# A change to a kernel

A Trainium2 kernel in raw Bass. Each change is traced through the code before it is run; then its result is given, and at the end why.

## The inputs

From the reference program:

~~~python
D_MODEL = 1024
BATCH = 1
SEQ = 1024
DEPTH = 2
HEAD_DIM = 64
A_HEADS = 4
A_QK = 2 * HEAD_DIM
A_V = 2 * HEAD_DIM
A_WIDTH = A_HEADS * A_V
B_HEADS = 8
B_DIM = HEAD_DIM
B_WIDTH = B_HEADS * B_DIM
DILATED_BRANCHES = ((128, 1), (512, 4), (2048, 16))
ATTN_BLOCK = 128
EVEN_IN = 2 * A_HEADS * A_QK + A_WIDTH + 3 * B_WIDTH
C_HEADS = 4
C_DK = D_MODEL // 2 // C_HEADS
C_DV = D_MODEL // C_HEADS
C_GATE_RANK = 16
C_TAU = 16.0
C_CHUNK = 64
ODD_IN = 2 * C_HEADS * C_DK + 2 * C_HEADS * C_DV + C_GATE_RANK
FFN_HIDDEN = -(-8 * D_MODEL // (3 * 256)) * 256
N_EVEN = (DEPTH + 1) // 2
N_ODD = DEPTH // 2
EPS = 1e-6
kernel_name = "hybrid_diffattn_dilated_gla_block"
f32 = jnp.float32
_drawn_inputs = setup_inputs
def setup_inputs(seed: int = 0) -> dict:
    key = jax.random.key(seed)
    ks = jax.random.split(key, 20)
    def w(k, shape, fan_in, gain=1.0):
        return jax.random.normal(k, shape, f32) * (gain * fan_in ** -0.5)
    return {
        "x": jax.random.normal(ks[0], (BATCH, SEQ, D_MODEL), f32),
        "c": jax.random.normal(ks[1], (BATCH, D_MODEL), f32),
        "ada_w": w(ks[2], (DEPTH, D_MODEL, 6 * D_MODEL), D_MODEL, 0.5),
        "ada_b": 0.01 * jax.random.normal(ks[3], (DEPTH, 6 * D_MODEL), f32),
        "norm_g": 1.0 + 0.02 * jax.random.normal(ks[4], (DEPTH, 4, D_MODEL), f32),
        "ev_w_in": w(ks[5], (N_EVEN, D_MODEL, EVEN_IN), D_MODEL),
        "ev_lambda": 0.1 * jax.random.normal(ks[6], (N_EVEN, 4, HEAD_DIM), f32),
        "ev_subln_g": 1.0 + 0.02 * jax.random.normal(ks[7], (N_EVEN, A_V), f32),
        "ev_w_out": w(ks[8], (N_EVEN, A_WIDTH + B_WIDTH, D_MODEL), A_WIDTH + B_WIDTH),
        "od_w_in": w(ks[9], (N_ODD, D_MODEL, ODD_IN), D_MODEL),
        "od_w_g2": w(ks[10], (N_ODD, C_GATE_RANK, C_HEADS * C_DK), C_GATE_RANK),
        "od_b_g2": 0.1 * jax.random.normal(ks[11], (N_ODD, C_HEADS * C_DK), f32),
        "od_head_g": 1.0 + 0.02 * jax.random.normal(ks[12], (N_ODD, C_DV), f32),
        "od_w_out": w(ks[13], (N_ODD, C_HEADS * C_DV, D_MODEL), C_HEADS * C_DV),
        "ffn_w_gate": w(ks[14], (DEPTH, D_MODEL, FFN_HIDDEN), D_MODEL),
        "ffn_w_up": w(ks[15], (DEPTH, D_MODEL, FFN_HIDDEN), D_MODEL),
        "ffn_w_down": w(ks[16], (DEPTH, FFN_HIDDEN, D_MODEL), FFN_HIDDEN),
    }
def setup_inputs(seed=0):
    import zlib
    import numpy as np
    out = dict(_drawn_inputs(seed))
    spreads = {}
    factors = {}
    for name, (base, spread) in spreads.items():
        noise = np.random.default_rng([zlib.crc32(name.encode()), seed]).standard_normal(out[name].shape)
        drawn = base * np.exp(spread * noise) if base else spread * noise
        out[name] = __import__('jax').numpy.asarray(drawn.astype(out[name].dtype))
    for name, factor in factors.items():
        out[name] = (out[name] * factor).astype(out[name].dtype)
    return out
~~~

## The kernel

This version passes the check below. Parts that the changes do not touch are left out, as marked.

~~~python
from contextlib import ExitStack
import math
import numpy as np
import concourse.bass as bass
from concourse import mybir
D = 1024
S = 1024
P = 128
KB = D // P
HALF = S // 2
A_HEADS, B_HEADS, HEAD_DIM = 4, 8, 64
C_HEADS, C_DK, C_DV, C_RANK, C_TAU = 4, 128, 256, 16, 16.0
FFN = 2816
FB = FFN // P
NIN = [24, 25]
EPS = 1e-6
SCORE_SCALE = HEAD_DIM ** -0.5
# ... lines 18 to 25 left out
USE_IN, USE_OUT, USE_FFN = [0, 0], [0, 0], [0, 0]
USE_OUT[0] = NIN[0]
USE_FFN[0] = USE_OUT[0] + 2 * KB
USE_IN[1] = USE_FFN[0] + 2 * FFN_UNITS
USE_OUT[1] = USE_IN[1] + 2 * NIN[1]
# ... lines 31 to 36 left out
def trunk_kernel(nc, xT, cT, weights, ada_w, ada_bT, norm_gT, lam_p, subln_g, w_g2, b_g2, head_g,
# ... lines 38 to 41 left out
    with ctx:
        def sb(name, shape, dt=f32):
            return ctx.enter_context(nc.sbuf_tensor(name, shape, dt))
        def sem(name):
            return ctx.enter_context(nc.semaphore(name))
# ... lines 47 to 54 left out
        h_hi = sb("h_hi", [P, KB, HALF], f32r)
        h_lo = sb("h_lo", [P, KB, HALF], f32r)
        w_raw = sb("w_raw", [P, 2, 1024])
        w_hi = sb("w_hi", [P, 2, 1024], f32r)
        w_lo = sb("w_lo", [P, 2, 1024], f32r)
# ... lines 60 to 69 left out
        ones = sb("ones", [P, P])
# ... lines 71 to 74 left out
        ada_b = sb("ada_b", [P, 96])
        mod = sb("mod", [P, 96])
# ... lines 77 to 79 left out
        ps = ctx.enter_context(nc.psum_tensor("ps", [P, 4096], f32))
        def bank(b, n=512):
            return ps[:, b * 512:b * 512 + n]
# ... lines 83 to 97 left out
        hh, hl = [h_hi, h1_hi], [h_lo, h1_lo]
# ... lines 99 to 105 left out
        bias = arena[:, 14336:16384].rearrange("p (c k) -> p c k", c=2)
# ... lines 107 to 110 left out
        acc_one = rinv[:, 0:2, :].rearrange("p c t -> p (c t)")
# ... lines 112 to 114 left out
        pr = [pr_flat[:, t:t + 2048].rearrange("p (c k) -> p c k", c=2) for t in (0, 2048)]
# ... lines 116 to 130 left out
        mx, nmx, rs = small[:, 0:16], small[:, 16:32], small[:, 32:48]
# ... lines 132 to 143 left out
        hi_done, lo_done = sem("w_hi_done"), sem("w_lo_done")
        unit_used = sem("unit_used")
# ... lines 146 to 153 left out
        ada_used, acc_done, ada_mm, mod_done = sem("ada_used"), sem("ada_summed"), sem("ada_mm"), sem("mod_done")
# ... lines 155 to 158 left out
        ch_done, qk_hi, qk_lo, v_out = sem("chunk_done"), sem("qk_high"), sem("qk_low"), sem("v_copied")
        y_hi, y_stored, y_full = sem("y_high"), sem("y_stored"), sem("y_loaded")
        s_done = [sem("scores0"), sem("scores1")]
        s_read = [sem("scores_read0"), sem("scores_read1")]
        nm_done, exp_done, w_done = sem("neg_max"), sem("exp_done"), sem("weights_done")
        ta_done, ta_free = sem("turned_a"), sem("turned_a_read")
        td_done, td_free = sem("turned_d"), sem("turned_d_read")
        pv_done, o_done = sem("pv_done"), sem("o_read")
# ... lines 167 to 174 left out
        waited = sem("wait_carried")
# ... lines 176 to 204 left out
        LANE = [8, 14]
# ... lines 206 to 215 left out
        def lane_count(kind, n, lane):
            return 1 + sum(g[1] == lane for m in range(n) for g in lanes(kind, m))
        def events(b, t):
            return LANE[0] * min(b, 4) + LANE[1] * max(b - 4, 0) + t
        def chunk_of(c):
            if c < 6:
                return ((0, 0), (1, 0), (0, 1), (1, 1), (2, 0), (2, 1))[c]
            return c // 2, c % 2
        def last_chunk(u):
            return (2, 3, 5)[u] if u < 3 else 2 * u + 1
        def chunk_bank(c):
# ... lines 227 to 232 stand in the diff
        def _(sp):
            sp.sem_inc(st_done, 16)
            sp.dma_start(cs[:, :], cT).then_inc(s_const, 16)
            sp.dma_start(ada_b[:, :], ada_bT).then_inc(s_const, 16)
# ... lines 237 to 254 left out
            def unit(pack, use, s):
                sp.wait_ge(lo_done, use + 1)
                src = weights[pack] if isinstance(pack, int) else weights[bass.ds(pack, 1)].rearrange("u p n -> (u p) n")
                sp.dma_start(w_raw[:, s, :], src).then_inc(raw_full[s], 16)
# ... lines 259 to 262 left out
            def project(half):
                use, n_ada = in_base(1, half), [12, 4][half]
# ... lines 265 to 293 left out
            def attention():
                raw(0)
                raw(1)
                sp.wait_ge(mod_done, 1)
# ... lines 298 to 336 left out
            def gated():
                sp.wait_ge(st_done, 16 * 2 * PAIRS_IN + 16)
                sp.wait_ge(hl_done, 8 * (h_job(1, 0, 1) + 1))
                sp.wait_ge(mod_done, 9)
# ... lines 341 to 352 left out
            for layer in range(2):
# ... lines 354 to 363 left out
                for half in range(2):
                    use = ffn_base(layer, half)
# ... lines 366 to 374 left out
        def _(pool):
            pool.sem_inc(lo_done, 2)
            def lo(use, s):
                pool.wait_ge(hi_done, use + 1)
                pool.tensor_tensor(w_lo[:, s, :], w_raw[:, s, :], w_hi[:, s, :].bitcast(f32),
                                   ALU.subtract).then_inc(lo_done, 1)
# ... lines 381 to 389 left out
            with pool.Fori(0, USE_OUT[1] // 2) as i:
# ... lines 391 to 395 left out
            with pool.Fori(USE_OUT[1] // 2, (USE_FFN[1] + 2 * FFN_UNITS) // 2) as i:
                for s in range(2):
                    lo(2 * i + s, s)
        @block.tensor
# ... lines 400 to 406 stand in the diff
                    if job is not None:
                        pe.wait_ge(hl_done, KB * job + k + 1)
                    if y_new and k == 0:
                        pe.wait_ge(y_full, 64)
                    if y_new and k == HEADS - 1:
# ... lines 412 to 430 stand in the diff
                        if down_before is not None:
                            pe.wait_ge((dn_ev0, dn_ev1)[s], 4 * down_before + j + 1)
                        pe.wait_ge((free0, free1)[s], tiles + 2 * i + j)
                        unit(use + 4 * i + 2 * j + s, (use + s) % 2, 2 * j + s, job if j == s == 0 else None)
            def pairs(layer, phase, half, use, tiles, n, job):
                post, pre = hosted(layer, phase, half)
                if phase == "out":
                    for i in range(PAIRS_OUT):
                        for s in range(2):
                            pe.wait_ge((free0, free1)[s], tiles + i)
                            if layer == 0:
                                unit(use + 2 * i + s, (use + s) % 2, 2 * (i % 2) + s, None, hh[half], hl[half],
                                     y_new=half == i == s == 0)
                            else:
                                unit(use + 2 * i + s, (use + s) % 2, 2 * (i % 2) + s, job if i == s == 0 else None)
# ... lines 446 to 450 left out
                two_pairs(use, tiles, 0, job, {("in", 1, 0): 1, ("ffn", 0, 1): 0, ("ffn", 1, 1): 2}.get((phase, layer, half)))
# ... lines 452 to 454 left out
                if pre:
                    two_pairs(use, tiles, 1, None)
# ... lines 457 to 461 left out
            def mean(layer, kind, half):
                n = stat_job(layer, kind, half)
                if n < 2:
                    pe.wait_ge(sq_done, n + 1)
                    for k in range(KB):
                        mm = pe.matmul(bank((7, 5)[n]), mean_w[:, :], (y3, sq1)[n][:, k, :], start=k == 0, stop=k == KB - 1)
                    mm.then_inc(mean_done, 1)
# ... lines 469 to 473 left out
            def ada_turn(n, groups, acc=ada_acc):
                pe.wait_ge(acc_done, n + 1)
                if n:
                    pe.wait_ge(mod_done, n)
                for g in range(groups):
                    for m in range(KB):
                        mm = pe.matmul(bank(6)[:, g * 8 + m:g * 8 + m + 1], acc[:, g, m * P:(m + 1) * P],
                                       ones[:, 0:1], start=True, stop=True)
                mm.then_inc(ada_mm, 1)
            def turn_v(b, group):
                pe.wait_ge(v_out, 2 * b + 2)
                for lane in range(2):
                    pe.wait_ge((ta_free, td_free)[lane], group)
                    for n in range(4):
                        m = 4 * lane + n
                        mm = pe.transpose(bank(4 + lane)[:, n * P:(n + 1) * P], v_sb[:, m * P:(m + 1) * P], ident[:, :])
                    mm.then_inc((ta_done, td_done)[lane], 1)
            def scores(n, b, slot):
                pe.wait_ge(s_read[0], 8 * b + n + 1)
                pe.wait_ge(s_read[1], 8 * b + n + 1)
                if n == 0:
                    pe.wait_ge(qk_lo, 4 * b + 4)
                W = 256 * ((n + 2) // 2)
                for k0 in range(0, W, 512):
                    w = min(512, W - k0)
                    for term, (q, k) in enumerate(((q_high, k_high), (q_low, k_high), (q_high, k_low))):
                        for c in range(2):
                            rows = slice(64 * c, 64 * c + 64)
                            mm = pe.matmul(ps[:, c * 1024 + k0:c * 1024 + k0 + w],
                                           q[slot][rows, n * P:(n + 1) * P], k[slot][rows, k0:k0 + w],
                                           start=term == 0, stop=term == 2)
                            if term == 2 and k0 + w == W:
                                mm.then_inc(s_done[c], 1)
            def attention_block(kind, b, slot, last=False):
                before = lambda t: events(b, t)
                def turn_weights(n, part=0):
                    count = [lane_count(kind, n, lane) + part for lane in range(2)]
                    if kind == 0:
                        pe.wait_ge(w_done, 8 * b + n + 1 + 1)
                    for c, lane, k0, m in lanes(kind, n):
                        if kind == 1 and k0 != 4 * part:
                            continue
                        if kind == 1:
                            pe.wait_ge(exp_done, 16 * b + 2 * n + c + 1 + 1)
                        pe.wait_ge((ta_free, td_free)[lane], before(count[lane]) + 1)
                        for i in range(m):
                            mm = pe.transpose(bank(4 + lane)[:, i * P:(i + 1) * P],
                                              pr[n % 2][:, c, (k0 + i) * P:(k0 + i + 1) * P], ident[:, :])
                        mm.then_inc((ta_done, td_done)[lane], 1)
                        count[lane] += 1
                def weigh(n):
                    pe.wait_ge(ta_free, before(lane_count(kind, n + 1, 0)) + 1)
                    pe.wait_ge(td_free, before(lane_count(kind, n + 1, 1)) + 1)
                    pe.wait_ge(o_done, 8 * b + n + 1)
                    if n == 0 and b:
                        pe.wait_ge(mod_done, min(b, 6) + 1)
                    for c in range(1 if kind == 0 else 2):
                        for kb in range(n + 1):
                            mm = pe.matmul(bank(6)[:, c * P:(c + 1) * P], wT[n % 2][c][:, kb, :],
                                           v_tok[:, kb, :], start=kb == 0, stop=kb == n)
                    mm.then_inc(pv_done, 1)
                def turn_out():
                    if kind == 0:
                        pe.wait_ge(o_ready, b + 1)
# ... lines 538 to 579 stand in the diff
                pe.wait_ge(free0, T_OUT[1] + 1)
                pe.wait_ge(free1, T_OUT[1] + 1)
                pe.wait_ge(glr_done, 2)
                pe.wait_ge(mod_done, 9)
                with pe.Fori(0, C_HEADS) as h:
                    pe.wait_ge(g_w, 32 * h + 32)
                    pe.wait_ge(g_yt, 4 * h + 1)
                    for n in range(2):
                        mm = pe.matmul(bank(n), wg2[:, :], glr[:, n * 512:(n + 1) * 512], start=True, stop=True)
                    mm.then_inc(g_z, 1)
# ... lines 590 to 592 left out
                    for n in range(4):
                        for i in range(2):
                            for b in range(2):
                                m = 2 * n + i
                                mm = pe.transpose(bank(4 + n)[:, i * 256 + b * P:i * 256 + (b + 1) * P],
                                                  gvr[:, b, m * P:(m + 1) * P], ident[:, :])
                        mm.then_inc(g_vt, 1)
                    pe.wait_ge(g_zread, 2 * h + 2)
                    for j in range(LEVELS + 1):
                        pe.wait_ge(g_x, 8 * h + j + 1)
                        pe.wait_ge(g_pred, 16 * h + 2 * max(0, j - 1) + 1)
                        for n in range(8):
                            t = slice(n * P, (n + 1) * P)
                            a, b = (gx[:, (j - 1) % 2, t], gx[:, (j - 1) % 2, t]) if j else (gk[:, t], gq[:, t])
                            mm = pe.matmul(bank(2 * (j % 2) + n // 4)[:, (n % 4) * P:(n % 4 + 1) * P], a, b,
                                           start=True, stop=True)
                        mm.then_inc(g_s, 1)
                        if j == 1:
                            pe.wait_ge(g_qk_done, 2 * h + 2)
                            for n in range(2):
                                pe.wait_ge(g_vtr, 4 * h + 4)
                                for i in range(4):
                                    m = 4 * n + i
                                    mm = pe.transpose(bank(4 + n)[:, i * P:(i + 1) * P], ke[:, m * P:(m + 1) * P], ident[:, :])
                                mm.then_inc(g_kt, 1)
                    pe.wait_ge(g_pred, 16 * h + 16 + 1)
                    pe.wait_ge(g_ktr, 2 * h + 2)
                    for n in range(8):
# ... lines 621 to 628 left out
                        mm = pe.matmul(bank(4 + n % 2)[:, 0:C_DV], attnT[:, n, :], gv_tok[:, n, :], start=True, stop=n == 0)
                        if n:
                            pe.wait_ge(g_st, 8 * h + n + 1)
                            mm = pe.matmul(bank(4 + n % 2)[:, 0:C_DV], qe[:, t], state, start=False, stop=True)
                        mm.then_inc(g_o, 1)
                    for b in range(2):
                        for n in range(2):
                            pe.wait_ge(g_on, 2 * h + n + 1)
                            for i in range(4):
                                mm = pe.transpose(bank(2 * b + n)[:, i * P:(i + 1) * P],
                                                  go[:, 4 * n + i, b * P:(b + 1) * P], ident[:, :])
                            mm.then_inc(g_ot, 1)
                pe.wait_ge(g_yt, 4 * C_HEADS + 1)
            def down(layer, half):
                use, d = ffn_base(layer, half) + 2 * FB, dn_idx(layer, half)
# ... lines 644 to 647 left out
                def row(i, s, first, last):
                    u = use + 2 * i + s
                    slot = (use + s) % 2
# ... lines 651 to 659 left out
                    for m in range(KB):
                        mm = pe.matmul(bank(m), w_lo[:, slot, cols[m]], a_hi[:, s, :], start=False, stop=last)
# ... lines 662 to 674 left out
            for layer in range(2):
                if layer == 0:
                    attention()
                else:
                    for half in range(2):
                        use = in_base(1, half)
# ... lines 681 to 696 left out
        def _(a):
            for count in (free0, exp_done, ta_free, o_done, g_or):
                a.sem_inc(count, 1)
            def hi_at(base, i, s):
                slot = (base + s) % 2
                a.wait_ge(raw_full[slot], 16 * ((base + s) // 2 + i) + 16)
                a.wait_ge(unit_used, base + 2 * i + s + 1)
                a.activation(w_hi[:, slot, :], w_raw[:, slot, :], ACT.Copy).then_inc(hi_done, 1)
            def hi_u(u):
                a.wait_ge(raw_full[u % 2], 16 * (u // 2) + 16)
                if u > 1:
                    a.wait_ge(ch_done, last_chunk(u - 2) + 1)
                a.activation(w_hi[:, u % 2, :], w_raw[:, u % 2, :], ACT.Copy).then_inc(hi_done, 1)
            def evict(c):
                u, half = chunk_of(c)
                b, j = divmod(u, 3)
                t = slice(half * HALF, (half + 1) * HALF)
                a.wait_ge(ch_done, c + 1)
                if j < 2:
                    a.activation((q_high, k_high)[j][b % 2][:, t], bank(chunk_bank(c)), ACT.Copy).then_inc(qk_hi, 1)
                else:
                    a.activation(v_sb[:, t], bank(chunk_bank(c)), ACT.Copy).then_inc(v_out, 1)
# ... lines 719 to 737 left out
            def root(layer, kind, half):
                a.wait_ge(mean_done, stat_job(layer, kind, half) + 1)
                a.activation(rinv[:, rinv_slot(kind, half), :], bank(5 if stat_job(layer, kind, half) == 1 else 7), ACT.Sqrt, bias=eps_c).then_inc(root_done, 1)
            def write_h(k, src, first_unit, norm=None):
                if k == 0:
                    a.wait_ge(unit_used, first_unit + 2)
                if norm:
# ... lines 745 to 748 left out
                    a.activation(dst[:, k, :], y3[:, k, :], ACT.Identity, bias=mod[:, sh:sh + 1]).then_inc(hh_done, 1)
                else:
                    a.activation(h_hi[:, k, :], src, ACT.Copy).then_inc(hh_done, 1)
# ... lines 752 to 768 left out
            def project(half):
# ... lines 770 to 772 left out
                def pair(i, j):
                    for s in range(2):
                        if half or i:
                            hi_at(base, i, s)
                    a.wait_ge(unit_used, base + 2 * i + 3)
# ... lines 778 to 788 left out
                hi_at(base + 24, 0, 0)
                a.wait_ge(glr_mm, half + 1)
                a.activation(glr[:, half * HALF:(half + 1) * HALF], bank(5), ACT.Copy).then_inc(glr_done, 1)
            def attention():
                a.wait_ge(lam_dot, 2)
                def copy_v(b, group):
# ... lines 795 to 800 stand in the diff
                    def copy_a(dst, m):
                        nonlocal count
# ... lines 803 to 814 stand in the diff
                        if kind == 0:
                            r = r0[:, 2 * n:2 * n + 1]
                            out = bank(6, P)
                            a.activation(junk, out, ACT.Square, scale=r, accum_out=ms[:, n:n + 1])
                            a.activation(o_sb[:, n, :], out, ACT.Copy, scale=r).then_inc(o_done, 1)
                        else:
                            a.wait_ge(w_done, 8 * b + n + 1 + 1)
                            for c in range(2):
# ... lines 823 to 869 stand in the diff
                with a.Fori(0, C_HEADS) as h:
                    a.wait_ge(g_z, h + 1)
                    a.activation(gd, ps[:, 0:1024], ACT.Abs, bias=bg2[:, :]).then_inc(g_zread, 1)
                    a.drain()
                    a.activation(gd, gd, ACT.Exp, scale=-1.0)
                    a.drain()
                    a.activation(gd, gd, ACT.Ln, bias=1.0).then_inc(g_sp, 1)
# ... lines 877 to 880 left out
                    for lv in range(LEVELS):
# ... lines 882 to 884 left out
                        a.activation(v[:, :, 0, :], v[:, :, 0, :], ACT.Exp, scale=-1.0 / C_TAU)
                        a.activation(v[:, :, 1, :], v[:, :, 1, :], ACT.Exp, scale=1.0 / C_TAU)
                        a.drain().then_inc(g_f, 1)
                        if lv == 0:
                            a.activation(qe, gb, ACT.Exp, scale=1.0 / C_TAU).then_inc(g_eb, 1)
                            a.activation(eblast, gb.rearrange("p (n t) -> p n t", t=P)[:, :, P - 1], ACT.Exp, scale=1.0 / C_TAU)\
                                .then_inc(g_eb, 1)
                            a.wait_ge(g_ekd, h + 1)
                            a.activation(ke, ke, ACT.Exp, scale=1.0 / C_TAU).then_inc(g_ek, 1)
# ... lines 894 to 906 left out
                    a.activation(ms, ms, ACT.Sqrt, bias=eps_c, scale=1.0 / C_DV).then_inc(g_root, 1)
# ... lines 908 to 911 left out
            a.activation(lam2, lam2, ACT.Exp).then_inc(lam_exp, 1)
# ... lines 913 to 918 left out
            a.wait_ge(mod_done, 1)
# ... lines 920 to 1005 left out
        def _(v):
# ... lines 1007 to 1019 left out
            def xn(layer, kind, half, k):
                g = 8 * (4 * layer + (0 if kind == 0 else 2)) + k
                v.scalar_tensor_tensor(y3[:, k, :], x[:, k, half * HALF:(half + 1) * HALF], gain[:, g:g + 1],
                                       rinv[:, half, :], ALU.mult, ALU.mult).then_inc(xn_done, 1)
            def h_low(layer, kind, half, k, src=None):
                v.wait_ge(hh_done, 8 * h_job(layer, kind, half) + k + 1)
                dst, high = (hl[half], hh[half]) if (layer, kind) == (0, 0) else (h_lo, h_hi)
                if kind == 1:
                    v.tensor_tensor(h_lo[:, k, :], src[:, k, :], h_hi[:, k, :].bitcast(f32), ALU.subtract).then_inc(hl_done, 1)
                else:
                    sh = 48 * layer + (0 if kind == 0 else 24) + k
                    v.scalar_tensor_tensor(dst[:, k, :], y3[:, k, :], mod[:, sh:sh + 1], high[:, k, :].bitcast(f32),
                                           ALU.add, ALU.subtract).then_inc(hl_done, 1)
# ... lines 1033 to 1035 left out
            def low(layer, kind, half, src=None):
# ... lines 1037 to 1075 left out
            def ada_unit(g, k, s, pair):
                v.wait_ge(ada_full[s], 16 * (pair - 8) + 16)
                v.scalar_tensor_tensor(ada_acc_at(g), ada_raw[:, s, :], cs[:, k:k + 1], ada_acc_at(g),
                                       ALU.mult, ALU.add).then_inc(ada_used, 1)
                v.drain()
            def ada_acc_at(g):
                if isinstance(g, int):
                    return ada_acc[:, g, :]
                return ada_acc[:, bass.ds(g, 1), :].rearrange("p u n -> p (u n)")
# ... lines 1085 to 1091 stand in the diff
                    if g in (1, 2, 4, 5):
                        o = 8 * (4 * layer + {1: 0, 2: 1, 4: 2, 5: 3}[g])
                        v.scalar_tensor_tensor(gain[:, o:o + 8], mod[:, 8 * grp:8 * grp + 8], 1.0, ng[:, o:o + 8],
                                               ALU.add, ALU.mult)
                v.drain().then_inc(mod_done, 1)
            def project(half):
# ... lines 1098 to 1103 left out
                def tile(i, j):
                    v.wait_ge(unit_used, base + 2 * i + 4)
# ... lines 1106 to 1126 left out
                v.drain().then_inc(acc_done, 1)
                columns(7 + half, ada0 // 4, groups)
            def evict(c):
                u, half = chunk_of(c)
                b, j = divmod(u, 3)
                t = slice(half * HALF, (half + 1) * HALF)
                high, lower = ((q_high, q_low), (k_high, k_low))[j]
                v.wait_ge(qk_hi, qk_count(c))
                v.tensor_tensor(lower[b % 2][:, t], bank(chunk_bank(c)), high[b % 2][:, t].bitcast(f32), ALU.subtract)\
                    .then_inc(qk_lo, 1)
            def ada_step(e):
                v.wait_ge(ada_full[e % 2], 16 * (e // 2) + 16)
                if e % 8 == 0:
                    v.tensor_scalar(acc_one, ada_two[:, e % 2, :], cs[:, 0:1], None, ALU.mult).then_inc(ada_used, 1)
                else:
                    v.scalar_tensor_tensor(acc_one, ada_two[:, e % 2, :], cs[:, e % 8:e % 8 + 1], acc_one, ALU.mult, ALU.add)\
                        .then_inc(ada_used, 1)
                if e % 8 == 7:
                    v.drain().then_inc(acc_done, 1)
                else:
                    v.drain()
            def attention():
                def biases(kind):
                    for c in range(kind + 1):
                        v.scalar_tensor_tensor(bias[:, c, :], dist, slope[:, c:c + 1], mask_bias, ALU.mult, ALU.add)
                    v.drain()
                def copy_v(b, group):
# ... lines 1154 to 1159 stand in the diff
                    def copy_d(dst, m):
                        nonlocal count
# ... lines 1162 to 1183 stand in the diff
                                if n > 1:
                                    v.wait_ge(pv_done, 8 * b + n)
                                copy_d(wT[n % 2][c][:, k0:k0 + m, :], m)
                    for n in range(8):
                        a0 = 2 * n
# ... lines 1189 to 1196 stand in the diff
                        v.wait_ge(exp_done, 16 * b + 2 * n + 2 + 1)
                        if kind == 0:
                            v.reciprocal(r0[:, a0:a0 + 2], rs[:, a0:a0 + 2])
                            v.drain()
                            v.scalar_tensor_tensor(coef, r0[:, a0 + 1:a0 + 2], neglam, rs[:, a0:a0 + 1], ALU.mult, ALU.mult)
                            v.drain()
                            K = P * (n + 1)
                            p = pr[n % 2]
                            v.scalar_tensor_tensor(p[:, 0, 0:K], p[:, 1, 0:K], coef, p[:, 0, 0:K], ALU.mult, ALU.add)\
                                .then_inc(w_done, 1)
                        else:
                            v.reciprocal(r0[:, a0:a0 + 2], rs[:, a0:a0 + 2]).then_inc(w_done, 1)
# ... lines 1209 to 1215 stand in the diff
                        v.memset(slope[:, 0:1], 0.5)
                        v.memset(slope[:, 1:2], 0.25)
                    else:
                        v.tensor_scalar(slope, slope, 0.25, None, ALU.mult)
# ... lines 1220 to 1225 stand in the diff
                        v.drain()
                        v.tensor_scalar(ms, ms, 1.0 - LAM_INIT, None, ALU.mult)
                        v.drain()
# ... lines 1229 to 1236 stand in the diff
                                       (t[:, half * HALF:(half + 1) * HALF] for t in (y_st_hi, y_st_lo)))
                        if kind == 0:
                            v.scalar_tensor_tensor(lower, bank(4 + half), sub_g, high.bitcast(f32), ALU.mult, ALU.subtract)\
                                .then_inc((ta_free, td_free)[half], 1)
# ... lines 1241 to 1252 stand in the diff
                v.wait_ge(st_done, 16 * 2 * PAIRS_IN + 16)
                v.memset(attnT, 0.0)
                v.drain()
                chunk = lambda t: t.rearrange("p (n t) -> p n t", t=P)
                with v.Fori(0, C_HEADS) as h:
                    v.wait_ge(g_w, 32 * h + 32)
                    v.wait_ge(g_zread, 2 * h + 1)
                    v.tensor_scalar(gb, ps[:, 0:1024], bg2[:, :], 0.0, ALU.add, ALU.min).then_inc(g_zread, 1)
                    v.wait_ge(g_qk, 32 * h + 32)
                    v.tensor_scalar(gq, gq, C_DK ** -0.5, None, ALU.mult)
# ... lines 1263 to 1266 left out
                    for n in range(8):
                        v.tensor_tensor_scan(gx[:, 0, n * P:(n + 1) * P], ones[:, :], gb[:, n * P:(n + 1) * P], 0.0, ALU.mult, ALU.add)
# ... lines 1269 to 1271 left out
                    def masked(j):
                        v.drain()
                        v.wait_ge(g_s, 8 * h + j + 1)
                        v.sem_inc(waited, 1)
# ... lines 1276 to 1280 left out
                    v.tensor_tensor(chunk(ke), chunk(gb)[:, :, P - 1:P].broadcast_to([P, 8, P]), chunk(gb), ALU.subtract).then_inc(g_ekd, 1)
                    for lv in range(LEVELS):
# ... lines 1283 to 1287 left out
                        if lv == 0:
                            v.wait_ge(g_eb, 2 * h + 2)
                            v.tensor_tensor(qe, qe, gq, ALU.mult).then_inc(g_qk_done, 1)
                            v.wait_ge(g_ek, h + 1)
                            v.tensor_tensor(ke, ke, gk, ALU.mult).then_inc(g_qk_done, 1)
                        masked(lv)
                    masked(LEVELS)
                    for n in range(7):
# ... lines 1296 to 1298 left out
                        else:
                            v.sem_inc(waited, 1)
                            v.drain()
                            v.wait_ge(g_o, 8 * h + n + 1)
                            v.scalar_tensor_tensor(state, state, eblast[:, n:n + 1], bank(6 + n % 2)[:, 0:C_DV],
                                                   ALU.mult, ALU.add).then_inc(g_st, 1)
# ... lines 1305 to 1313 left out
                    for b in range(2):
                        for n in range(2):
                            v.wait_ge(g_ot, 4 * h + 2 * b + n + 1)
                            dst = yT[:, bass.ds(2 * h + b, 1), n * 512:(n + 1) * 512].rearrange("p u t -> p (u t)")
                            v.scalar_tensor_tensor(dst, bank(2 * b + n), hg[:, b:b + 1], gvr[:, b, n * 512:(n + 1) * 512],
                                                   ALU.mult, ALU.mult).then_inc(g_yt, 1)
# ... lines 1320 to 1326 left out
            for i in range(2):
                v.tensor_tensor_reduce(out=junk[:, 64 * i:64 * i + 64], in0=lamv[:, 128 * i:128 * i + 64], in1=lamv[:, 128 * i + 64:128 * i + 128],
                                       scale=1.0, scalar=0.0, op0=ALU.mult, op1=ALU.add, accum_out=lam2[:, i:i + 1])
# ... lines 1330 to 1418 left out
    x, c, ada_w, ada_b, norm_g = (np.asarray(t) for t in (x, c, ada_w, ada_b, norm_g))
# ... lines 1420 to 1437 left out
    copies = (d <= 128).astype(int) + ((d % 4 == 0) & (d <= 512)) + (d % 16 == 0)
# ... lines 1439 to 1466 left out
~~~

## The check

Each version is built for the chip and then run in the instruction-level simulator with its race detector on. The run must end, and the outputs must be finite and agree with the reference within bounds. A version can fail by a data race, a semaphore race, a deadlock, NaN or inf, wrong values, a read of memory that it has not written, or a refusal by the build. The simulator fills memory that was never written with NaN and refuses most reads of bytes that still belong to an earlier tile.

## Change 1, to the kernel above

~~~diff
--- before.py
+++ after.py
@@ -227,6 +227,7 @@
             return 7 if c >= 6 or c % 2 == 0 else 6
         def qk_count(c):
             return 4 * (c // 6) + c % 6 + 1
+        ADA_COL = 448
         def v_count(c):
             return 2 * (c // 6) + c % 6 - 3
         @block.sync
@@ -400,7 +401,7 @@
         def _(pe):
             pe.sem_inc(unit_used, 2)
             pe.sem_inc(pv_done, 1)
-            def unit(use, s, b, job=None, high=h_hi, low=h_lo, y_new=False, done=unit_used):
+            def unit(use, s, b, job=None, high=h_hi, low=h_lo, y_new=False, done=unit_used, ada=None):
                 pe.wait_ge(hi_done, use + 1)
                 for k in range(KB):
                     w = w_hi[:, s, k * P:(k + 1) * P]
@@ -412,19 +413,44 @@
                         pe.wait_ge(blk_done, HEADS + 1)
                     pe.matmul(bank(b), w, high[:, k, :], start=k == 0, stop=False)
                     pe.matmul(bank(b), w, low[:, k, :], start=False, stop=False)
+                    if ada is not None:
+                        ada_column(ada, k)
                 pe.wait_ge(lo_done, use + 3)
                 for k in range(KB):
                     mm = pe.matmul(bank(b), w_lo[:, s, k * P:(k + 1) * P], high[:, k, :], start=False, stop=k == KB - 1)
                 mm.then_inc(done, 1)
-            def chunk(c):
-                u, half = chunk_of(c)
+            def chunk_bank_free(c):
                 if c > 1:
                     before = c - 2 if c < 7 else c - 1
                     if before % 6 < 4:
                         pe.wait_ge(qk_lo, qk_count(before))
                     else:
                         pe.wait_ge(v_out, v_count(before))
-                unit(u, u % 2, chunk_bank(c), half if c in (0, 2) else None, hh[half], hl[half], done=ch_done)
+            def chunk(c, ada=None):
+                u, half = chunk_of(c)
+                chunk_bank_free(c)
+                unit(u, u % 2, chunk_bank(c), half if c in (0, 2) else None, hh[half], hl[half], done=ch_done, ada=ada)
+            def chunk_part(c, part):
+                u, half = chunk_of(c)
+                if part == 0:
+                    chunk_bank_free(c)
+                    pe.wait_ge(hi_done, u + 1)
+                if part == 2:
+                    pe.wait_ge(lo_done, u + 3)
+                w, h = ((w_hi, hh), (w_hi, hl), (w_lo, hh))[part]
+                for k in range(KB):
+                    mm = pe.matmul(bank(7), w[:, u % 2, k * P:(k + 1) * P], h[half][:, k, :],
+                                   start=part == k == 0, stop=part == 2 and k == KB - 1)
+                if part == 2:
+                    mm.then_inc(ch_done, 1)
+            def ada_column(n, m):
+                if m == 0:
+                    pe.wait_ge(acc_done, n + 1)
+                    pe.wait_ge(mod_done, n)
+                    pe.wait_ge(o_done, 8 * n + 1)
+                mm = pe.matmul(bank(6)[:, ADA_COL + m:ADA_COL + m + 1], acc_one[:, m * P:(m + 1) * P], ones[:, 0:1], start=True, stop=True)
+                if m == KB - 1:
+                    mm.then_inc(ada_mm, 1)
             def two_pairs(use, tiles, i, job, down_before=None):
                 for j in range(2):
                     for s in range(2):
@@ -538,42 +564,53 @@
                     else:
                         pe.wait_ge(o_done, 8 * b + 8 + 1)
                     for lane in range(2):
-                        pe.wait_ge((ta_free, td_free)[lane], before(LANE[kind] + (not last)))
+                        pe.wait_ge((ta_free, td_free)[lane], before(LANE[kind]))
                         for n in range(4):
                             mm = pe.transpose(bank(4 + lane)[:, n * P:(n + 1) * P], o_sb[:, 4 * lane + n, :], ident[:, :])
                         mm.then_inc((ta_done, td_done)[lane], 1)
-                scores(1, b, slot)
+                ahead = 6 * (b + 1)
                 for n in range(8):
                     if kind == 1:
                         turn_weights(n)
+                        if n == 7 and not last:
+                            chunk_part(ahead + 4, 2)
                         if n:
                             weigh(n - 1)
                     if n < 6:
                         scores(n + 2, b, slot)
                     if kind == 0:
                         turn_weights(n)
+                        if n == 7:
+                            chunk_part(ahead + 4, 2)
                         if n:
                             weigh(n - 1)
                     elif n > 3:
                         turn_weights(n, 1)
-                    if n < 6 and not last:
-                        chunk(6 * (b + 1) + n)
-                        if (b, n) == (6, 5):
-                            pe.drain().then_inc(unit_used, 24)
+                    if not last:
+                        if n < 4:
+                            chunk(ahead + n, b if n == 0 and 0 < b < 7 else None)
+                        elif n in (5, 6):
+                            chunk_part(ahead + 4, n - 5)
+                if not last:
+                    scores(0, b + 1, 1 - slot)
                 weigh(7)
                 if not last:
-                    turn_v(b + 1, before(LANE[kind]))
-                    scores(0, b + 1, 1 - slot)
+                    for part in range(3):
+                        chunk_part(ahead + 5, part)
+                    if b == 6:
+                        pe.drain().then_inc(unit_used, 24)
+                    scores(1, b + 1, 1 - slot)
                 turn_out()
+                if not last:
+                    turn_v(b + 1, before(LANE[kind] + 1))
             def attention():
                 for c in range(6):
                     chunk(c)
                 turn_v(0, 1)
                 scores(0, 0, 0)
+                scores(1, 0, 0)
                 for b in range(HEADS):
                     attention_block(b // 4, b, b % 2, b == HEADS - 1)
-                    if b < 6:
-                        ada_turn(b + 1, 1, acc_one.rearrange("p (g n) -> p g n", g=1))
                 pe.wait_ge(ta_free, 4 * sum(LANE) + 1)
                 pe.wait_ge(td_free, 4 * sum(LANE) + 1)
             def gated():
@@ -795,6 +832,12 @@
                     a.wait_ge(pv_done, 8 * b + 1)
                     a.wait_ge(ta_done, group)
                     a.activation(v_tok[:, 0:4, :], bank(4).rearrange("p (m q) -> p m q", q=P), ACT.Copy).then_inc(ta_free, 1)
+                def exps(b, n):
+                    for c in range(2):
+                        a.wait_ge(nm_done, 8 * b + n + 1)
+                        K = P * (n + 1)
+                        a.activation(pr[n % 2][:, c, 0:K], pr[n % 2][:, c, 0:K], ACT.Exp, bias=nmx[:, 2 * n + c:2 * n + c + 1],
+                                     accum_out=rs[:, 2 * n + c:2 * n + c + 1]).then_inc(exp_done, 1)
                 def block_(kind, b, slot, last):
                     before = lambda t: events(b, t)
                     count = 1
@@ -803,12 +846,6 @@
                         count += 1
                         a.wait_ge(ta_done, before(count))
                         a.activation(dst, bank(4)[:, 0:m * P].rearrange("p (m q) -> p m q", q=P), ACT.Copy).then_inc(ta_free, 1)
-                    def exps(n):
-                        for c in range(2):
-                            a.wait_ge(nm_done, 8 * b + n + 1)
-                            K = P * (n + 1)
-                            a.activation(pr[n % 2][:, c, 0:K], pr[n % 2][:, c, 0:K], ACT.Exp, bias=nmx[:, 2 * n + c:2 * n + c + 1],
-                                         accum_out=rs[:, 2 * n + c:2 * n + c + 1]).then_inc(exp_done, 1)
                     def output(n):
                         a.drain()
                         a.wait_ge(pv_done, 8 * b + n + 1 + 1)
@@ -823,47 +860,54 @@
                                 op = a.activation(o_sb[:, n, 64 * c:64 * c + 64], bank(6)[:, 192 * c:192 * c + 64], ACT.Copy,
                                                   scale=r0[:, 2 * n + c:2 * n + c + 1])
                             op.then_inc(o_done, 1)
-                    exps(0)
                     def copies(n):
                         for c, lane, k0, m in lanes(kind, n):
                             if lane == 0:
                                 if n > 1:
                                     a.wait_ge(pv_done, 8 * b + n)
                                 copy_a(wT[n % 2][c][:, k0:k0 + m, :], m)
-                    exps(1)
+                    exps(b, 1)
                     for n in range(1, 8):
                         copies(n - 1)
                         if n > 1:
                             output(n - 2)
                         if n < 7:
-                            exps(n + 1)
-                        if n < 7 and not last:
+                            exps(b, n + 1)
+                        if n < 5 and not last:
                             evict(6 * (b + 1) + n - 1)
                         if n == 3 and not last:
                             hi_u(3 * b + 5)
-                        if n in (5, 7) and b < 6:
-                            hi_u(3 * b + 6 + n // 6)
-                        if n == 7 and b == 6:
-                            hi_at(USE_OUT[0], 0, 0)
-                            hi_at(USE_OUT[0], 0, 1)
+                        if n == 5 and b < 6:
+                            hi_u(3 * b + 6)
                     if kind == 0:
                         load_sqrt()
+                    copies(7)
                     output(6)
-                    copies(7)
+                    if not last:
+                        evict(6 * (b + 1) + 4)
                     output(7)
                     if kind == 0:
                         a.drain()
                         a.activation(ms, ms, ACT.Sqrt, bias=eps_c, scale=1.0 / P).then_inc(sub_root, 1)
                     if not last:
-                        copy_v(b + 1, before(LANE[kind]))
+                        exps(b + 1, 0)
+                        evict(6 * (b + 1) + 5)
+                    if b < 6:
+                        hi_u(3 * b + 7)
+                    elif b == 6:
+                        hi_at(USE_OUT[0], 0, 0)
+                        hi_at(USE_OUT[0], 0, 1)
                     if 0 < b < HEADS - 1:
                         a.wait_ge(y_stored, 32 * b)
                     for half in range(2):
-                        a.wait_ge((ta_done, td_done)[half], before(LANE[kind] + (not last)))
+                        a.wait_ge((ta_done, td_done)[half], before(LANE[kind]))
                         dst = hh[half][:, b, :] if last else y_st_hi[:, half * HALF:(half + 1) * HALF]
                         a.activation(dst, bank(4 + half), ACT.Copy if kind else ACT.Identity,
                                      **({} if kind else {"scale": sub_g})).then_inc(y_hi, 1)
+                    if not last:
+                        copy_v(b + 1, before(LANE[kind] + 1))
                 copy_v(0, 1)
+                exps(0, 0)
                 for b in range(HEADS):
                     block_(b // 4, b, b % 2, b == HEADS - 1)
             def gated():
@@ -1085,7 +1129,8 @@
             def columns(n, first, groups):
                 v.wait_ge(ada_mm, n + 1)
                 w = 8 * groups
-                v.tensor_tensor(mod[:, 8 * first:8 * first + w], bank(6, w), ada_b[:, 8 * first:8 * first + w], ALU.add)
+                col = 6 * 512 + (ADA_COL if 0 < n < 7 else 0)
+                v.tensor_tensor(mod[:, 8 * first:8 * first + w], ps[:, col:col + w], ada_b[:, 8 * first:8 * first + w], ALU.add)
                 v.drain()
                 for grp in range(first, first + groups):
                     layer, g = divmod(grp, 6)
@@ -1154,6 +1199,21 @@
                     v.wait_ge(pv_done, 8 * b + 1)
                     v.wait_ge(td_done, group)
                     v.tensor_copy(v_tok[:, 4:8, :], bank(5).rearrange("p (m q) -> p m q", q=P)).then_inc(td_free, 1)
+                def biased(kind, b, n):
+                    for c in range(2):
+                        K = P * (n + 1)
+                        col = 2 * n + c
+                        v.wait_ge(s_done[c], 8 * b + n + 1)
+                        if n > 1:
+                            v.wait_ge(ta_done, events(b, lane_count(kind, n - 1, 0)))
+                            v.wait_ge(td_done, events(b, lane_count(kind, n - 1, 1)))
+                        v.sem_inc(waited, 1)
+                        v.tensor_tensor_reduce(out=pr[n % 2][:, c, 0:K], in0=ps[:, c * 1024:c * 1024 + K],
+                                               in1=bias[:, c if kind else 0, 1024 - K:1024], scale=SCORE_SCALE,
+                                               scalar=-3.0e38, op0=ALU.add, op1=ALU.max,
+                                               accum_out=mx[:, col:col + 1]).then_inc(s_read[c], 1)
+                    v.drain()
+                    v.tensor_scalar(nmx[:, 2 * n:2 * n + 2], mx[:, 2 * n:2 * n + 2], -1.0, None, ALU.mult).then_inc(nm_done, 1)
                 def block_(kind, b, last=False):
                     before = lambda t: events(b, t)
                     count = 1
@@ -1162,22 +1222,6 @@
                         count += 1
                         v.wait_ge(td_done, before(count))
                         v.tensor_copy(dst, bank(5)[:, 0:m * P].rearrange("p (m q) -> p m q", q=P)).then_inc(td_free, 1)
-                    def biased(n):
-                        for c in range(2):
-                            K = P * (n + 1)
-                            col = 2 * n + c
-                            v.wait_ge(s_done[c], 8 * b + n + 1)
-                            if n > 1:
-                                v.wait_ge(ta_done, before(lane_count(kind, n - 1, 0)))
-                                v.wait_ge(td_done, before(lane_count(kind, n - 1, 1)))
-                            v.sem_inc(waited, 1)
-                            v.tensor_tensor_reduce(out=pr[n % 2][:, c, 0:K], in0=ps[:, c * 1024:c * 1024 + K],
-                                                   in1=bias[:, c if kind else 0, 1024 - K:1024], scale=SCORE_SCALE,
-                                                   scalar=-3.0e38, op0=ALU.add, op1=ALU.max,
-                                                   accum_out=mx[:, col:col + 1]).then_inc(s_read[c], 1)
-                        v.drain()
-                        v.tensor_scalar(nmx[:, 2 * n:2 * n + 2], mx[:, 2 * n:2 * n + 2], -1.0, None, ALU.mult).then_inc(nm_done, 1)
-                    biased(0)
                     def copies(n):
                         for c, lane, k0, m in lanes(kind, n):
                             if lane == 1:
@@ -1189,8 +1233,8 @@
                         if n and kind == 1:
                             copies(n - 1)
                         if n < 7:
-                            biased(n + 1)
-                        if n == 0 and 0 < b < 7:
+                            biased(kind, b, n + 1)
+                        if n == 1 and 0 < b < 7:
                             columns(b, b + 1, 1)
                         if n and kind == 0:
                             copies(n - 1)
@@ -1209,7 +1253,8 @@
                         if 0 < n < 5 and not last:
                             evict(6 * (b + 1) + n - 1)
                         if b < 6:
-                            ada_step(8 * b + n)
+                            for e in ((), (), (0, 1), (2, 3), (4,), (5,), (6,), (7,))[n]:
+                                ada_step(8 * b + e)
                     copies(7)
                     if b == 3:
                         v.wait_ge(tab_full, 48)
@@ -1220,6 +1265,7 @@
                     v.drain()
                     if not last:
                         biases((b + 1) // 4)
+                        biased((b + 1) // 4, b + 1, 0)
                     if kind == 0:
                         v.wait_ge(sub_root, b + 1)
                         v.reciprocal(ms, ms)
@@ -1229,8 +1275,6 @@
                         v.tensor_tensor(o_sb, o_sb, ms.rearrange("p (n u) -> p n u", u=1).broadcast_to([P, 8, P]), ALU.mult)
                     if kind == 0:
                         v.drain().then_inc(o_ready, 1)
-                    if not last:
-                        copy_v(b + 1, before(LANE[kind]))
                     for half in range(2):
                         v.wait_ge(y_hi, 2 * b + half + 1)
                         high, lower = ((hh[half][:, b, :], hl[half][:, b, :]) if last else
@@ -1241,12 +1285,15 @@
                         else:
                             v.tensor_tensor(lower, bank(4 + half), high.bitcast(f32), ALU.subtract)\
                                 .then_inc((ta_free, td_free)[half], 1)
+                    if not last:
+                        copy_v(b + 1, before(LANE[kind] + 1))
                     v.drain().then_inc(blk_done, 1)
                 v.wait_ge(tab_full, 32)
                 v.memset(slope, 0.25)
                 v.drain()
                 biases(0)
                 copy_v(0, 1)
+                biased(0, 0, 0)
                 for b in range(HEADS):
                     block_(b // 4, b, b == HEADS - 1)
             def gated():
~~~

### Trace

1. Hunks in diff order.
 - `ADA_COL = 448`; `unit` gains `ada`.
 - Chunk hunk: `chunk_bank_free`, `chunk_part` (bank 7; `hi_done`, `lo_done`, `ch_done`) and `ada_column` (bank 6, columns 448..455; `acc_done`, `mod_done`, `o_done`, `ada_mm`).
 - PE block: `scores(0)` and `scores(1)` of the next block move into the tail. Chunk 4 is split over n=5,6,7 and chunk 5 goes after `weigh(7)`. `turn_out` now precedes `turn_v`, and `ada_turn` leaves the head loop.
 - ACT: `exps` takes b; evictions 4 and 5, `hi_u(3b+7)`, `hi_at` and `copy_v` move; `copies(7)` precedes `output(6)`.
 - DVE: `columns` reads the new column; `biased` takes b and runs for n=0 in the previous tail; `columns` moves to n=1; `ada_step` is regrouped; `copy_v` goes last.

2. `ada_column`, first trip b=1. `chunk(12, 1)` runs on PE at n=0, and k=0..7 gives m=0..7, filling 448..455, inside bank 6's 512 columns. The operands `acc_one` and `ones` are those that `ada_turn` used. Could `start=True` break an open accumulation? The Trainium skill's PSUM page says first_mm clears bits over the whole bank and the written quadrants. In bank 6 the last group is `weigh(7)` of block 0, closed with `stop=kb == n`; `weigh(0)` of block 1 comes at n=1. The group open meanwhile is in bank 7. No group is harmed.

3. Do bank 6's other users collide with it? ACT's last reads are `output(7)` of block b-1. `pe.wait_ge(o_done, 8 * n + 1)` with n=1 asks 9: the initial 1 plus eight outputs. DVE reads after `ada_mm` n+1, and the next PE write, `weigh(0)`, waits `mod_done` at `min(b, 6) + 1` = 2, set by `columns(1)`. For b=6 the value is 7, set by `columns(6)`. The reader uses `col = 6 * 512 + ADA_COL` exactly for 0<n<7, the same n that PE passes (`0 < b < 7`); `columns(0)` and `columns(7+half)` keep column 0.

4. Is `acc_one` overwritten before the matmuls read it? The next writer is `ada_step(8b)`, now at n=2. `columns(b, ...)` at n=1 on the same queue waits for `ada_mm`, raised by m=7. In the other direction `acc_done` n+1 comes from e%8==7 at n=7 of block b-1. The tuple covers e=0..7 once each. At n=3 four steps are done, as in the old schedule. SP's own body is left out.

5. Could moving `columns` to n=1 deadlock with `weigh(0)`? DVE at n=1 first runs `biased(2)` (in kind 1 after `copies(0)`), needing `scores(2)` and `turn_weights(0)`, both issued at PE n=0. Then `columns` needs `ada_mm`, also from PE n=0. `turn_weights(1)` needs w_done of n=1 (kind 0), which DVE reaches after `columns`, or exps(1) (kind 1). No cycle.

6. Chunk 4 split, b=0, c=10, u=5. Parts: w_hi×hh with start at k=0, w_hi×hl, w_lo×hh with stop at k=7. Does another write enter bank 7 between n=5 and n=7? Chunks 0..3 end at n=3, and scores, turns and weigh use banks 0-6. Can w_hi slot 1 be replaced midway? `hi_u(7)` waits `last_chunk(5) + 1` = 12, the end of chunk 11. `hi_u(6)` fills slot 0 after ch_done 10, chunk 9. Part 0's hi_done 6 comes from `hi_u(5)` at ACT n=3, and part 2's lo_done 8 is 2 + 6. Pool writes w_lo only after hi_done, so the same guard holds.

7. Chunk 5: `chunk_bank_free(11)` has before=10, `v_out` at `v_count(10)` = 3. Evictions 4 and 5 of the first set gave 2, and evict(10) gives the third after `output(6)`. `output(6)` needs `weigh(6)`, issued at PE n=7, and `copies(7)` needs `turn_weights(7)`, earlier still. `weigh(7)` needs both and precedes chunk 5. At the next block c=12 asks v_count(11)=4, met by evict(11). Closed.

8. v_sb: evict(10) follows chunk 10's completion, which PE issues after `turn_v(0)`. The skill's TensorE page says matmuls complete in program order, so the old v_sb is already read. At b=6 the drain adds 24 after chunk 47; `hi_at(24,...)` asks 25 and 26 against 2+24.

9. Tail order of scores. `scores(0, 1)` waits s_read 9, the read of `biased(0,7)`; with the implied initial 1 this is the eighth read, at DVE n=6. Its `qk_lo` wait of 8 is met by DVE evictions at n=1..4. `scores(1, 1)` waits 10, needing `biased(1,0)`, which DVE runs after `copies(7)` and `biases`; that needs only `scores(0,1)`. `o_ready` comes later on DVE, after ACT's sub_root, and sub_root needs only `weigh(7)`. ACT issues the Sqrt before `exps(b+1, 0)`, so no loop forms.

10. Does `biased(b+1, 0)` overwrite pr[0] while `turn_weights(6)` still reads it? It has no ta_done wait for n=0. It waits s_done of `scores(0, b+1)`, issued after `turn_weights(7)` (and part 1 for kind 1). In-order PE completion covers both lanes. The same argument covers pr[1] for `biased(b+1,1)`. ACT's exp on pr[0] waits nm_done, raised after that DVE write and a drain.

11. mx, nmx and rs columns 0:2: ACT's old reading of nmx was seen through exp_done, and DVE's rs reads precede nm_done. The kind switch at b=3 runs `biases(1)` with its drain before `biased(1, 4, 0)`.

12. Lane events. Block 0, kind 0: turn_v is event 1, six weight groups are 2..7, `turn_out` is now 8 and `turn_v` 9. Waits: turn_out on free 8 (`before(LANE)`), readers on done 8, turn_v and copy_v on 9 = events(1,1). The next block's lane_count starts at 1, so the sums agree. For b=3: 32 and 33 = events(4,1); kind 1 uses 14 per block.

13. Banks 4 and 5: ACT reads first, DVE's lower half waits y_hi and raises ta_free/td_free, and `turn_v` waits for that. `copy_v` also waits pv_done 8(b+1)+1, the end of `weigh(7)`, so v_tok is free. o_sb's next writer, `output(0)` of the next block, follows a `weigh(0)` issued after `turn_out`. blk_done now follows copy_v; nothing printed before copy_v waits for this block's blk_done.

14. Start and end: `scores(1,0,0)` waits s_read 2; DVE's new `biased(0,0,0)` follows `copy_v(0,1)`, and ACT's `exps(0,0)` follows its copy_v. For the last block no next-block chunk, score, `biased`, `exps`, eviction, `turn_v` or `copy_v` is issued.

15. Nothing found fails. The riskiest new access is `ada_column` writing bank 6 beside the outputs, closed by `pe.wait_ge(o_done, 8 * n + 1)` before and the `mod_done` wait in `weigh(0)` after. SP's unprinted order leaves some doubt. The forecast is a pass.

Verdict before the run: it passes the check (chance of passing: 84 in 100).

### Result

The version passed the check. It also gave the right result on a Trainium2 chip.

## Why change 1 passed

A near version failed with a data race:

~~~text
PsumBankConflict: PSUM bank conflict (core 0): Activation READ(ps) and the earlier PE WRITE(ps) both use PSUM bank 6, partitions 0-31, and nothing orders them: the earlier instruction is PE instruction #528 and engine Activation is only synchronized with PE instructions through #516.
Prior Instruction I-1490 :  PE Matmult out=[dt.float32@ps_set+3523:[[4096, 128], [1, 1]]] in=[dt.float32@ones_set:[[128, 128], [1, 1]], dt.float32@rinv_set+384:[[1536, 128], [1, 128]]] start_tensor_calc=True stop_tensor_calc=True tile_size=(128, 128) tile_position=(0, 0) 
[cut]
~~~

From that version to this one (the hunks that bear on the fault; 2 others are left out):

~~~diff
--- before.py
+++ after.py
@@ -448,4 +448,5 @@
                     pe.wait_ge(acc_done, n + 1)
                     pe.wait_ge(mod_done, n)
+                    pe.wait_ge(o_done, 8 * n + 1)
                 mm = pe.matmul(bank(6)[:, ADA_COL + m:ADA_COL + m + 1], acc_one[:, m * P:(m + 1) * P], ones[:, 0:1], start=True, stop=True)
                 if m == KB - 1:
@@ -551,4 +552,6 @@
                     pe.wait_ge(td_free, before(lane_count(kind, n + 1, 1)) + 1)
                     pe.wait_ge(o_done, 8 * b + n + 1)
+                    if n == 0 and b:
+                        pe.wait_ge(mod_done, min(b, 6) + 1)
                     for c in range(1 if kind == 0 else 2):
                         for kb in range(n + 1):
@@ -585,6 +588,6 @@
                         turn_weights(n, 1)
                     if not last:
-                        if 0 < n < 5:
-                            chunk(ahead + n - 1, b if n == 1 and 0 < b < 7 else None)
+                        if n < 4:
+                            chunk(ahead + n, b if n == 0 and 0 < b < 7 else None)
                         elif n in (5, 6):
                             chunk_part(ahead + 4, n - 5)
@@ -1232,5 +1235,5 @@
                         if n < 7:
                             biased(kind, b, n + 1)
-                        if n == 2 and 0 < b < 7:
+                        if n == 1 and 0 < b < 7:
                             columns(b, b + 1, 1)
                         if n and kind == 0:
~~~

The easiest place to break is bank 6, now shared by the outputs that ACT reads and by columns 448 to 455.

The near version issued the columns with the chunk at `n == 1`, after `weigh(0)`. Its message shows a PE write at `ps_set+3523`, which is 6·512 + 448 + 3, so m=3, with `rinv` (`acc_one`) as stationary operand. ACT was synchronized only through PE #516. The gap to #528 is twelve, as many as the chunk's two matmuls plus one column over k=0..3. So #516 is likely the last matmul of `weigh(0)` in a kind 0 block, and the reader likely `output(0)`, released by `pv_done`. Nothing ordered that read with the later columns. Disjoint columns do not help: the message and the Trainium skill's PSUM page both go by bank and quadrant.

Here `chunk(ahead + n, b if n == 0 and 0 < b < 7 else None)` puts the columns before `weigh(0)`. Before them, `pe.wait_ge(o_done, 8 * n + 1)` covers the previous block's eight outputs; `turn_out` had already waited for these, directly or through `o_ready`. After them, `pe.wait_ge(mod_done, min(b, 6) + 1)` holds `weigh(0)` until DVE's `columns` has read. ACT's next read then waits for `pv_done`.

The trace in hindsight. Step 3 decided it: it bounded the bank 6 columns by `o_done` before and `mod_done` after, with 9 and 2 for b=1 and 7 for b=6, and all recount. Step 5 showed that moving `columns` to n=1 makes no cycle.

One detail is false: step 1 says that `scores(0)` of the next block moves into the tail, but it already stood there after `turn_v`; the change moves it ahead of `weigh(7)`, and only `scores(1)` is new in the tail. Steps 9 and 10 use the right order.

Step 9 rested on an initial 1 in `s_read` that is not printed, step 12 on the left-out `lanes`, and step 4 on the unprinted SP body. The simulator pass settles these for the simulator, and the reported chip result is a correct output there.

To carry over. When a small matmul result is parked in spare columns of a PSUM bank that another engine reads, place its write and its read between the bank's last old read and its next write, and name the wait at each end: disjoint columns do not separate engines.
